# A change to a kernel

A Trainium2 kernel in raw Bass. Each change is traced through the code before it is run; then its result is given, and at the end why.

## The inputs

From the reference program:

~~~python
D_MODEL = 1024
BATCH = 1
SEQ = 512
DEPTH = 1
GRID_W = 64
CTX_LEN = 256
RET_HEADS = 4
RET_QK_DIM = 128
RET_V_DIM = 256
RET_CHUNK = 128
ROPE_THETA = 10000.0
RET_QK_W = RET_HEADS * RET_QK_DIM
RET_V_W = RET_HEADS * RET_V_DIM
SGU_GROUPS = 4
SGU_CHUNK = 128
SGU_WIDTH = 1024
N_EXPERTS = 16
EC_CAPACITY_FACTOR = 2
D_EXPERT = 1024
LN_EPS = 1e-6
DEEPNORM_ALPHA = (2.0 * DEPTH) ** 0.25
DEEPNORM_BETA = (8.0 * DEPTH) ** -0.25
IN_WIDTHS = (RET_QK_W, RET_QK_W, RET_V_W, RET_V_W, SGU_WIDTH, SGU_WIDTH, D_MODEL, D_MODEL)
IN_OFFSETS = tuple(sum(IN_WIDTHS[:i + 1]) for i in range(len(IN_WIDTHS) - 1))
D_IN = sum(IN_WIDTHS)
kernel_name = "hybrid_retention_sgu_ecmoe_dit"
~~~

The reference program's inputs, by name, type and shape:

~~~text
x: float32 [1, 512, 1024]
c: float32 [1, 1024]
ctx: float32 [1, 256, 1024]
c_ctx: float32 [1024]
w_ada: float32 [1, 1024, 6144]
b_ada: float32 [1, 6144]
w_in: float32 [1, 1024, 7168]
b_in: float32 [1, 7168]
ret_decay_f: float32 [1, 4]
ret_decay_b: float32 [1, 4]
ret_gn_w: float32 [1, 1024]
ret_gn_b: float32 [1, 1024]
sgu_ln_w: float32 [1, 1024]
sgu_ln_b: float32 [1, 1024]
sgu_w: float32 [1, 4, 128, 128]
sgu_b: float32 [1, 4, 128]
w_pa: float32 [1, 1024, 1024]
w_pb: float32 [1, 1024, 1024]
w_o: float32 [1, 1024, 1024]
b_o: float32 [1, 1024]
ln1_w: float32 [1, 1024]
ln1_b: float32 [1, 1024]
w_router: float32 [1, 1024, 16]
b_router: float32 [1, 16]
w_gate: float32 [1, 16, 1024, 1024]
w_up: float32 [1, 16, 1024, 1024]
w_down: float32 [1, 16, 1024, 1024]
ln2_w: float32 [1, 1024]
ln2_b: float32 [1, 1024]
~~~

## The kernel

This version passes the check below. Parts that the changes do not touch are left out, as marked.

~~~python
from contextlib import ExitStack
import numpy as np
import concourse.bass as bass
from concourse import mybir
F32 = mybir.dt.float32
F32R = mybir.dt.float32r
ALU = mybir.AluOpType
ACT = mybir.ActivationFunctionType
AX_X = mybir.AxisListType.X
P = 128
BANKS = 8
BANK = 512
# ... lines 13 to 24 left out
        self.number, self.bank, self.drainer = {}, {}, {}
        self.names, self.turn = [], 0
    def add(self, name, drainer, bank=None, banks=BANKS):
        if bank is None:
            bank = self.turn % banks
            self.turn = bank + 1
        self.number[name] = len(self.names) + 1
        self.bank[name], self.drainer[name] = bank, drainer
        self.names.append(name)
# ... lines 34 to 40 left out
def shape_constants(seq, heads_dim):
# ... lines 42 to 56 left out
    rope = np.stack([both, turn, both * scale, turn * scale], 1).astype(np.float32)
    return table, np.ascontiguousarray(rope.reshape(seq // P, P, 4, heads_dim))
def mixer_and_experts(nc, t):
    x_d, ctx_d, out_d = t["x"], t["ctx"], t["out"]
    _, SEQ, D = x_d.shape
    CTX = ctx_d.shape[1]
    HEADS = t["ret_decay_f"].shape[1]
    D_IN = t["w_in"].shape[2]
    NE = t["w_gate"].shape[1]
    FE = t["w_gate"].shape[3]
    DK = 128
    DV = t["ret_gn_w"].shape[1] // HEADS
    QW, VW = HEADS * DK, HEADS * DV
    GROUPS = t["sgu_w"].shape[1]
    T, C, K = SEQ // P, CTX // P, D // P
    CAP = CAPACITY_FACTOR * SEQ // NE
    PAIRS = NE // 2
    CHUNKS = 12
    assert (T, C, K, CAP, QW, VW, FE) == (4, 2, 8, 64, 512, 1024, 1024)
    OFF_Q, OFF_K, OFF_V = 0, QW, 2 * QW
    OFF_G = OFF_V + VW
    OFF_U, OFF_VS, OFF_GA, OFF_GB = OFF_G + VW, OFF_G + VW + D, OFF_G + VW + 2 * D, OFF_G + VW + 3 * D
    assert OFF_GB + D == D_IN
    w_in, w_pa, w_pb, w_o = (t[n][0] for n in ("w_in", "w_pa", "w_pb", "w_o"))
    GROUP_LIST = [("k", w_in, OFF_K), ("q", w_in, OFF_Q), ("v0", w_in, OFF_V), ("v1", w_in, OFF_V + 512),
# ... lines 82 to 86 left out
    ORDER = [g[0] for g in GROUP_LIST]
    number_of = {name: i for i, name in enumerate(ORDER)}
# ... lines 89 to 91 left out
    J = Jobs()
# ... lines 93 to 98 left out
    J.turn = 0
# ... lines 100 to 124 left out
    for half in range(2):
# ... lines 126 to 130 left out
    J.add("swT", "act")
    group_jobs("vs0")
    group_jobs("vs1")
    for half in range(2):
        group_jobs(f"u{half}")
        for c in range(4 * half, 4 * half + 4):
            J.add(("sp", c), "dve")
    for i in range(8):
# ... lines 139 to 149 stand in the diff
    raw_uses = [("ada", k) for k in range(K)]
    rows_left = [("row", n) for n in range(2 * K)]
    raw_uses += [(ORDER[0], 0), (ORDER[0], 1)]
    for gi, g in enumerate(ORDER):
        if gi + 1 < len(ORDER):
            raw_uses += [(ORDER[gi + 1], 0), (ORDER[gi + 1], 1)]
# ... lines 156 to 159 left out
    with ExitStack() as ctx:
        small_at = [SBUF_START]
        def small(name, shape, dt=F32):
# ... lines 163 to 167 left out
        def at(kib, name, shape, dt=F32):
            return nc.alloc_sbuf_tensor_at(name, list(shape), dt, offset=place(kib))
        def sem(name):
            return ctx.enter_context(nc.semaphore(name))
        ps = ctx.enter_context(nc.psum_tensor("banks", [P, BANKS, BANK], F32))
        ident_slots = small("ident_slots", [P, P + 64 + 4])
# ... lines 174 to 177 left out
        vec_rows = small("vec_rows", [80, P])
# ... lines 179 to 195 left out
        decay = small("decay", [P, 2 * HEADS])
        decay_w = small("decay_w", [P, 4, 2 * HEADS])
# ... lines 198 to 201 left out
        w_router = small("w_router_s", [P, K, NE])
        b_router = small("b_router_s", [NE, 1])
# ... lines 204 to 210 left out
        w_hi = at(32, "w_hi", [P, 2, 2048], F32R)
        w_lo = at(48, "w_lo", [P, 2, 2048], F32R)
        h_hi = at(64, "h_hi", [P, K, SEQ], F32R)
        h_lo = at(80, "h_lo", [P, K, SEQ], F32R)
        x_in = at(96, "x_in", [P, T + C, D])
# ... lines 216 to 220 left out
        tables = at(202, "tables", [P, 6 * P])
# ... lines 222 to 226 left out
        b_row = at(160, "b_row", [P, 2 * QW + VW])
        rope = at(168, "rope", [P, T, 4, DK])
# ... lines 229 to 246 left out
        mod_rows = at(152, "mod_rows", [P, 4 * D])
# ... lines 248 to 259 left out
        b_o = at(112, "b_o_s", [P, D])
        ln_rows = at(200, "ln_rows", [P, 2, D])
        ln_tmp = at(144, "ln_tmp", [P, 2, D])
        h2 = at(112, "h2", [P, T, D])
# ... lines 264 to 271 left out
        RING = 8
# ... lines 273 to 284 left out
        ln2_rows = at(64, "ln2_rows", [P, 2, D])
        raw_landed = [sem(f"raw_landed{i}") for i in range(RAW)]
        ring_landed = [sem(f"ring_landed{i}") for i in range(RING)]
        vec_landed = sem("vec_landed")
        x_landed = [sem(f"x_landed{i}") for i in range(T + C)]
        ident_landed = sem("ident_landed")
        tables_landed = sem("tables_landed")
        decay_landed = sem("decay_landed")
        b_row_landed = sem("b_row_landed")
        rope_landed = sem("rope_landed")
        router_landed = sem("router_landed")
# ... lines 296 to 301 left out
        b_o_landed = sem("b_o_landed")
        ln1_landed = sem("ln1_landed")
        ln2_landed = sem("ln2_landed")
# ... lines 305 to 314 left out
        ada_used = sem("ada_used")
# ... lines 316 to 318 left out
        hi_made = sem("hi_made")
        lo_made = sem("lo_made")
        half_used = sem("half_used")
        exp_in = sem("exp_in")
# ... lines 323 to 334 left out
        y_made = sem("y_made")
        rows_summed = sem("rows_summed")
        w_applied = sem("w_applied")
# ... lines 338 to 343 stand in the diff
        acc_scaled = sem("acc_scaled")
        h2_split = sem("h2_split")
        out_ready = sem("out_ready")
# ... lines 347 to 349 left out
        chunk_used = sem("chunk_used")
# ... lines 351 to 356 left out
        def wait_full(eng, job):
            eng.wait_ge(bank_full, J.full(job))
        def wait_drained(eng, job):
            eng.wait_ge(drained_by[J.drainer[job]], J.drained(job))
        def bank(job):
            return ps[:, J.bank[job], :]
        def last_job(g):
            return (g, T + C - 1) if g in WITH_CTX else (g, 3)
        def wait_raw(eng, use):
            n = raw_at[use]
# ... lines 367 to 372 stand in the diff
            if half == 0:
                eng.wait_ge(half_used, gi)
            else:
                wait_full(eng, last_job(ORDER[gi - 1]))
        vec = nc.vector
        act_e = nc.scalar
# ... lines 379 to 387 stand in the diff
                    was, was_part = raw_uses[n - RAW]
                    if was == "ada":
                        sp.wait_ge(ada_used, was_part + 1)
# ... lines 391 to 397 stand in the diff
                elif kind == "row":
                    k, side = part % K, part // K
                    sp.dma_start(slot, w_ada[k * P:(k + 1) * P, 2 * D * (1 + side):2 * D * (2 + side)])\
                        .then_inc(raw_landed[n % RAW], 16)
                else:
                    _, w, first = GROUP_LIST[number_of[kind]]
                    rows = w[part * 4 * P:(part + 1) * 4 * P, first:first + 512].rearrange("(k p) n -> p k n", p=P)
                    sp.dma_start(slot.rearrange("p (k n) -> p k n", k=4), rows).then_inc(raw_landed[n % RAW], 16)
            def load_chunk(i, c):
                pair, m = c // CHUNKS, c % CHUNKS
                for e in range(2):
                    sp.dma_start(ring[c % RING][:, e, :, :], expert_w[m // 4][4 * i + (2 * pair + e), m % 4])\
                        .then_inc(ring_landed[c % RING], 16)
            for c in range(2 * CHUNKS):
                if c == 0:
                    wait_full(sp, ("gb1", 3))
                    sp.wait_ge(ln1_landed, 32)
# ... lines 415 to 421 stand in the diff
                if c >= RING:
                    sp.wait_ge(chunk_used, c - RING + 1)
                load_chunk(0, c)
            with sp.Fori(1, PAIRS // 2) as i:
# ... lines 426 to 431 stand in the diff
                    sp.wait_ge(out_ready, i + 1)
                else:
                    sp.wait_ge(last_ready, 1)
                sp.dma_start(out_v[i], xa[:, i, :]).then_inc(stored, 16)
            sp.wait_ge(stored, 16 * T)
        @block.gpsimd
        def _(pool):
# ... lines 439 to 442 left out
            def rsqrt(out, var, n):
                turn[0] += 1
                pool.wait_ge(var_ready, turn[0])
                pool_e.tensor_scalar(out, var, LN_EPS, None, ALU.add).then_inc(eps_added, 1)
                pool.wait_ge(eps_added, turn[0])
# ... lines 448 to 453 stand in the diff
            pool.wait_ge(rows_zeroed, 1)
            pool.dma_start(mod_rows[0:1, :], t["b_ada"][:, 2 * D:6 * D]).then_inc(rows_started, 16)
            wait_full(pool, ("oT", 7))
            for j, row in enumerate((t["b_in"][0, OFF_VS:OFF_VS + D], t["sgu_ln_w"][0], t["sgu_ln_b"][0])):
                pool.dma_start(vs_rows[:, j, :], row.partition_broadcast(P)).then_inc(vs_rows_landed, 16)
# ... lines 459 to 465 left out
                    pool_e.tensor_tensor(vs_s[:, i - 1, :], vs_s[:, i - 1, :], vs_rows[:, 2, :], ALU.add)\
                        .then_inc(vs_made, 1)
# ... lines 468 to 476 stand in the diff
                rsqrt(l_rstd[:, 2 * i:2 * i + 1], l_moments[:, 2 * i, 1:2], 1)
            def h2_rsqrt(i):
# ... lines 479 to 482 left out
            def h2_shift(i):
                pool.wait_ge(sc_applied, i + 1)
                pool_e.tensor_tensor(h2[:, i, :], h2[:, i, :], mod_rows[:, D:2 * D], ALU.add).then_inc(h2_made, 1)
            pool.wait_ge(ln1_landed, 32)
            for i in range(T + 2):
                if i < T:
# ... lines 489 to 495 stand in the diff
            wait_full(pool, ("wo1", 3))
# ... lines 497 to 505 stand in the diff
                if i >= 1:
                    pool.wait_ge(w_applied, T + i)
                    pool_e.tensor_tensor(xa[:, i - 1, :], xa[:, i - 1, :], ln2_rows[:, 1, :], ALU.add)\
# ... lines 509 to 533 stand in the diff
            for i in range(T + C):
                for h in range(2):
                    wait_full(act, ("xT", i, h))
                    act_e.activation(xn_t[:, 4 * h:4 * h + 4, i * P:(i + 1) * P],
                                     bank(("xT", i, h)).rearrange("p (k n) -> p k n", k=4), ACT.Copy)\
                        .then_inc(act_drained, 1)
            def high_part(gi, half):
                use = (ORDER[gi], half)
                wait_raw(act, use)
                wait_weights_free(act, gi, half)
                act_e.activation(w_hi[:, half, :], raw_slot(use), ACT.Copy).then_inc(hi_made, 1)
            wait_full(act, "modrow")
            act_e.activation(mod_t[:, :], bank("modrow"), ACT.Copy).then_inc(act_drained, 1)
            wait_drained(act, "mod")
            wait_drained(act, ("xT", T + C - 1, 1))
            for k in range(K):
                if k >= 2:
                    act.wait_ge(h_split, k - 1)
# ... lines 552 to 560 stand in the diff
                act.wait_ge(exp_in, 2)
                act_e.activation(zeta[:, :, :], zeta_arg[:, :, :], ACT.Exp).then_inc(exp_out, 1)
                act.wait_ge(tables_landed, 16)
                for s in range(2):
                    for h in range(HEADS):
                        act_e.activation(xi[:, s, h, :], tables[:, (4 + s) * P:(5 + s) * P], ACT.Exp,
                                         scale=log_gamma[:, s * HEADS + h:s * HEADS + h + 1]).then_inc(exp_out, 1)
                for h in range(HEADS):
                    act_e.activation(mask[:, h, :], tables[:, 0:P], ACT.Exp,
# ... lines 570 to 572 left out
            def retention():
                def transposed(h):
                    for name, dst in (("qT", q_t), ("kT", k_t)):
                        wait_full(act, (name, h))
                        act_e.activation(dst[:, h % 2, :], bank((name, h)), ACT.Copy).then_inc(act_drained, 1)
                def first_state(h):
                    wait_full(act, ("kv0", h))
                    act_e.activation(state[:, :, 0, :], bank(("kv0", h)).rearrange("p (s v) -> p s v", s=2),
                                     ACT.Copy).then_inc(act_drained, 1)
# ... lines 582 to 584 left out
                for h in range(HEADS):
# ... lines 586 to 589 left out
                    for j in range(2):
                        wait_full(act, ("o", h, j))
                        act_e.activation(o_s[:, 2 * j:2 * j + 2, h * DV:(h + 1) * DV],
                                         bank(("o", h, j)).rearrange("p (n v) -> p n v", n=2),
                                         ACT.Copy).then_inc(act_drained, 1)
# ... lines 595 to 597 left out
            def drain(g):
                half = int(g[-1])
                for j in range(4):
# ... lines 601 to 605 left out
                    elif g in ("pa0", "pa1"):
                        act_e.activation(ya[:, c, :], bank((g, j)), ACT.Copy).then_inc(act_drained, 1)
                    elif g in ("pb0", "pb1"):
# ... lines 609 to 612 left out
                        act_e.activation(pb_s[:, j, :], bank((g, j)), ACT.Copy).then_inc(act_drained, 1)
# ... lines 614 to 618 left out
                    else:
# ... lines 620 to 623 left out
                        first = 48 if g.startswith("ga") else 56
                        act_e.activation(gate_s[:, n % 2, :], bank((g, j)), ACT.Sigmoid,
                                         bias=cols[:, first + c:first + c + 1]).then_inc(act_drained, 1)
            def gelu_vs(half):
                for i in range(T):
                    wait_drained(act, (f"vs{half}", i))
                    v = vs_s[:, i, half * 512:(half + 1) * 512]
                    act_e.activation(v, v, ACT.Gelu_apprx_tanh).then_inc(gelu_done, 1)
# ... lines 632 to 666 left out
            act.wait_ge(router_landed, 32)
# ... lines 668 to 674 left out
            wait_drained(act, "lgT")
            act_e.activation(logits[:, :, :], logits[:, :, :], ACT.Exp).then_inc(exp_out, 1)
            wait_full(act, "affT")
            act_e.activation(aff_t[:, :], bank("affT")[0:NE, :], ACT.Copy).then_inc(act_drained, 1)
            for i in range(T):
                act_e.activation(h2_hi[:, i, :], h2[:, i, :], ACT.Copy).then_inc(h2_copied, 1)
            for i in range(T):
                act_e.activation(xa[:, i, :], xa[:, i, :], ACT.Copy, scale=ALPHA).then_inc(acc_scaled, 1)
            def pair_of_experts(i, pair):
# ... lines 684 to 688 left out
                for h in range(2):
                    act.wait_ge(pair_full, full + (3 + h))
                    act_e.activation(xs[:, 4 * h:4 * h + 4, :], ps[:, 2 + h, :].rearrange("p (k n) -> p k n", k=4),
                                     ACT.Copy).then_inc(pair_act, 1)
                act.wait_ge(pair_full, full + 5)
                act_e.activation(sel_t[:, :], ps[:, 6, :], ACT.Copy).then_inc(pair_act, 1)
                act.wait_ge(chunk_used, 24 * i + (12 * pair + 4))
                for h in range(2):
                    act_e.activation(silu_s[:, h * 512:(h + 1) * 512], ps[:, h, :], ACT.Silu).then_inc(pair_act, 1)
                for h in range(2):
                    act.wait_ge(pair_full, full + (7 + h))
                    act_e.activation(hid_t[:, 4 * h:4 * h + 4, :], ps[:, 4 + h, :].rearrange("p (k n) -> p k n", k=4),
                                     ACT.Copy).then_inc(pair_act, 1)
# ... lines 702 to 711 left out
        def _(dve):
            steps = [0]
            def step(ins):
                steps[0] += 1
                ins.then_inc(dve_step, 1)
                dve.wait_ge(dve_step, steps[0])
# ... lines 718 to 724 left out
            def normalise(dst, src, mo, rs):
                groups_of_var[0] += 1
                dve.wait_ge(rstd_ready, groups_of_var[0])
                return vec.tensor_scalar(dst, src, mo[:, 0:1], rs, ALU.subtract, ALU.mult)
# ... lines 729 to 732 left out
            for i in range(T + C + 1):
                if i < T + C:
                    dve.wait_ge(x_landed[i], 16)
                    moments_of(x_in[:, i, :], stats[:, i, :, :], moments[:, i, :])
# ... lines 737 to 746 stand in the diff
                step(vec.reciprocal(s2, s))
                step(vec.tensor_tensor(s, y, s2, ALU.mult))
                step(vec.tensor_tensor(s2, s, s, ALU.mult))
                step(vec.tensor_scalar(q, s2, 1.0 / 17.0, None, ALU.mult))
                for n in (15, 13, 11, 9, 7, 5, 3):
                    step(vec.scalar_tensor_tensor(q, q, 1.0 / n, s2, ALU.add, ALU.mult))
                step(vec.scalar_tensor_tensor(q, q, 1.0, s, ALU.add, ALU.mult))
                step(vec.tensor_scalar(s, decay[:, :], 0.0, None, ALU.min))
                step(vec.scalar_tensor_tensor(log_gamma[:, :], q, -2.0, s, ALU.mult, ALU.add))
# ... lines 756 to 759 left out
                ins.then_inc(exp_in, 1)
# ... lines 761 to 763 left out
            def masks():
# ... lines 765 to 769 left out
                step(vec.tensor_tensor(back, back, tri_b, ALU.mult))
                vec.tensor_tensor(mask[:, :, :], mask[:, :, :], back, ALU.add).then_inc(masks_made, 1)
            wait_full(dve, "mod")
            step(vec.tensor_tensor(mod[:, :, :].rearrange("p (j b) x -> p b j x", b=4),
                                   bank("mod").rearrange("p (b j x n) -> p b j x n", b=4, j=4, x=2)[:, :, :, :, 0],
                                   cols[:, 16:32].rearrange("p (j b) -> p b j", b=4).unsqueeze(3)
                                   .broadcast_to([P, 4, 4, 2]), ALU.add))
            vec.tensor_scalar(mod[:, 8:16, :], mod[:, 8:16, :], 1.0, None, ALU.add).then_inc(dve_drained, 1)
            def low_part(gi, half):
# ... lines 779 to 785 stand in the diff
                return vec.tensor_tensor(lo, src, hi, ALU.subtract)
            for k in range(K):
                dve.wait_ge(h_made, 2 * k + 2)
                vec.tensor_copy(h_hi[:, k, :], h_tmp[:, k % 2, 0:SEQ])
                step(vec.tensor_copy(hc_hi[:, k, :], h_tmp[:, k % 2, SEQ:]))
# ... lines 791 to 799 stand in the diff
                    if g == "k":
                        dst = k_s[:, j, :] if j < T else kc_s[:, j - T, :]
                        row = b_row[:, OFF_K:OFF_K + QW]
                    elif g == "q":
                        dst, row = q_s[:, j, :], b_row[:, OFF_Q:OFF_Q + QW]
                    else:
                        lo = 512 * int(g[1])
                        dst = v_s[:, j, lo:lo + 512] if j < T else vc_s[:, j - T, lo:lo + 512]
                        row = b_row[:, OFF_V + lo:OFF_V + lo + 512]
                    wait_full(dve, (g, j))
                    vec.tensor_tensor(dst, bank((g, j)), row, ALU.add).then_inc(dve_drained, 1)
            def turn(z, which, g):
                dve.wait_ge(rope_landed, 16)
# ... lines 813 to 826 left out
            def weigh_keys(h):
                cut = slice(h * DK, (h + 1) * DK)
# ... lines 829 to 907 left out
                    vec.scalar_tensor_tensor(acc, raw_slot(("row", m)), cols[:, k:k + 1], acc,
                                             ALU.mult, ALU.add).then_inc(rows_summed, 1)
            def gate_retention(half):
                for j in range(4):
# ... lines 912 to 914 left out
                    vec.tensor_tensor(ya[:, c, :], ya[:, c, :], gate_s[:, c % 2, :], ALU.mult).then_inc(gated, 1)
# ... lines 916 to 921 left out
            def vs_normalised():
                for i in range(T + 1):
# ... lines 924 to 926 left out
                    if i >= 1:
                        v = vs_s[:, i - 1, :]
                        step(normalise(v, v, v_moments[:, i - 1, :], v_rstd[:, i - 1:i]))
                        vec.tensor_tensor(v, v, vs_rows[:, 1, :], ALU.mult).then_inc(vs_scaled, 1)
            def gated_spatial(c):
# ... lines 932 to 935 left out
                wait_full(dve, ("sp", c))
# ... lines 937 to 940 left out
                wait_drained(dve, ("sp", c))
# ... lines 942 to 944 left out
            def mixed(half):
                for j in range(4):
# ... lines 947 to 955 left out
                    vec.tensor_tensor(y_lo[:, c, :], prod[:, c % 2, :], y_hi[:, c, :], ALU.subtract).then_inc(y_made, 1)
            def residual():
                dve.wait_ge(b_o_landed, 16)
                wait_drained(dve, ("row", 7))
# ... lines 960 to 964 left out
            def mixed_out(g, i):
                half = int(g[-1])
                cut = slice(half * 512, (half + 1) * 512)
                wait_full(dve, (g, i))
                vec.tensor_tensor(ln_tmp[:, i % 2, cut], bank((g, i)), mod_rows[:, cut], ALU.mult)\
                    .then_inc(dve_drained, 1)
                wait_drained(dve, (g, i))
                step(vec.tensor_tensor(xa[:, i, cut], xa[:, i, cut], ln_tmp[:, i % 2, cut], ALU.add))
            def ln_stats(n, src):
                moments_of(src, l_stats[:, n, :, :], l_moments[:, n, :])
            def ln_bias(n):
                groups_of_var[0] += 1
                dve.wait_ge(rstd_ready, groups_of_var[0])
                vec.scalar_tensor_tensor(l_nmr[:, n:n + 1], l_moments[:, n, 0:1], -1.0, l_rstd[:, n:n + 1],
                                         ALU.mult, ALU.mult).then_inc(nmr_made, 1)
            def ln1_scaled(i):
                dve.wait_ge(ln1_landed, 32)
                dve.wait_ge(normed, LATE.index(2 * i) + 1)
# ... lines 983 to 989 stand in the diff
                if gi + 1 < len(ORDER):
                    low_part(gi + 1, 0)
# ... lines 992 to 1000 left out
                    gate_retention(int(g[-1]))
                if g in ("gb0", "gb1"):
# ... lines 1003 to 1010 stand in the diff
                    log_gammas()
                    turn(k_s, 1, "k")
                if g == "q":
# ... lines 1014 to 1022 left out
                if g == "vs1":
                    vs_normalised()
                if g in ("u0", "u1"):
# ... lines 1026 to 1032 stand in the diff
                    ln_stats(2 * i, xa[:, i, :])
                if 1 <= i <= T:
                    dve.wait_ge(b_applied, i)
# ... lines 1036 to 1044 left out
            wait_full(dve, "lgT")
            lg = bank("lgT")[:, 0:T * NE].rearrange("p (t e) -> p t e", t=T)
            step(vec.tensor_reduce(soft[:, 0, :], lg, AX_X, ALU.max))
            vec.tensor_tensor(logits[:, :, :], lg, soft[:, 0, :].unsqueeze(2).broadcast_to([P, T, NE]),
                              ALU.subtract).then_inc(dve_drained, 1)
# ... lines 1050 to 1052 left out
            vec.tensor_tensor(aff[:, :, :], logits[:, :, :], soft[:, 2, :].unsqueeze(2).broadcast_to([P, T, NE]),
                              ALU.mult).then_inc(exp_in, 1)
# ... lines 1055 to 1062 left out
            vec.tensor_scalar(rank[:, :], rank[:, :], -1.0, None, ALU.add).then_inc(exp_in, 1)
# ... lines 1064 to 1068 left out
            def expert_outputs(i, pair):
# ... lines 1070 to 1078 left out
                dve.wait_ge(chunk_used, 24 * i + (12 * pair + 8))
                for h in range(2):
                    dve.wait_ge(pair_act, act_side + (6 + h))
                    vec.tensor_tensor(hid[:, h * 512:(h + 1) * 512], ps[:, 2 + h, :],
                                      silu_s[:, h * 512:(h + 1) * 512], ALU.mult).then_inc(pair_dve, 1)
                dve.wait_ge(chunk_used, 24 * i + (12 * pair + 12))
                dve.wait_ge(pair_dve, own + 4)
                for h in range(2):
                    cut = slice(h * 512, (h + 1) * 512)
                    vec.scalar_tensor_tensor(ye[:, cut], ps[:, 6 + h, :], gate_col[:, 0:1],
                                             mod_rows[:, 3 * D + h * 512:3 * D + (h + 1) * 512],
                                             ALU.mult, ALU.mult).then_inc(pair_dve, 1)
                for h in range(2):
                    cut = slice(h * 512, (h + 1) * 512)
                    dve.wait_ge(pair_act, act_side + (10 + h))
                    vec.tensor_tensor(ye_lo[:, cut], ye[:, cut], ye_hi[:, cut], ALU.subtract).then_inc(pair_dve, 1)
# ... lines 1095 to 1110 left out
            dve.wait_ge(ln2_landed, 32)
            for i in range(T + 1):
                if i < T:
                    for h in range(2):
                        add_outputs(PAIRS // 2 - 1, 1, 2 * i + h)
                    dve.wait_ge(pair_dve, 16 * (PAIRS - 1) + 8 + 2 * (i + 1))
# ... lines 1117 to 1122 left out
            step(ln2_scaled(T - 1))
            vec.tensor_tensor(xa[:, T - 1, :], xa[:, T - 1, :], ln2_rows[:, 1, :], ALU.add).then_inc(last_ready, 1)
        @block.tensor
        def _(pe):
            mm, flip = nc.tensor.matmul, nc.tensor.transpose
            def begin(job):
# ... lines 1129 to 1135 stand in the diff
            wait_drained(pe, "cols")
            pe.wait_ge(c_spread, 1)
            def modulation(k):
                wait_raw(pe, ("ada", k))
                w = raw_slot(("ada", k))
# ... lines 1141 to 1143 left out
                ins.then_inc(ada_used, 1)
# ... lines 1145 to 1156 left out
            pe.wait_ge(ada_used, K)
# ... lines 1158 to 1163 left out
            def product(job, a_hi, a_lo, b_hi, b_lo, first, last):
                o = bank(job)
                mm(o, a_hi, b_hi, start=first, stop=False)
                mm(o, a_hi, b_lo, start=False, stop=False)
                return mm(o, a_lo, b_hi, start=False, stop=last)
            def group(g, hi, lo, ready=None):
# ... lines 1170 to 1178 stand in the diff
                        for j, job in enumerate(jobs):
                            if k == 0:
                                begin(job)
                            cut = slice(j * P, (j + 1) * P)
                            if g in WIDE:
                                ins = product(job, w[0][:, cut], w[1][:, cut], hi[:, k, :], lo[:, k, :],
# ... lines 1185 to 1187 left out
                            else:
                                cut = slice((j - T) * P, (j - T + 1) * P)
# ... lines 1190 to 1208 left out
            def states(h):
                pe.wait_ge(kz_made, h + 1)
                wait_drained(pe, ("v1", T + C - 1))
                cut = slice(h * DV, (h + 1) * DV)
# ... lines 1213 to 1226 left out
                for n in range(T):
                    cut = slice(n * P, (n + 1) * P)
                    ins = mm(bank(("sc", h))[:, cut], k_t[:, h % 2, cut], q_t[:, h % 2, cut], start=True, stop=True)
                ins.then_inc(bank_full, 1)
            def outputs(h):
                wait_drained(pe, ("sc", h))
                pe.wait_ge(q_made, h + 1)
                for j in range(2):
                    begin(("o", h, j))
                    for n in (2 * j, 2 * j + 1):
                        o = bank(("o", h, j))[:, (n % 2) * DV:(n % 2 + 1) * DV]
                        cut = slice(n * P, (n + 1) * P)
# ... lines 1239 to 1291 left out
            group("pb1", s_hi, s_lo)
# ... lines 1293 to 1295 left out
            def out_tile(g, j, half):
                cut = slice(j * P, (j + 1) * P)
                for k in range(4 * half, 4 * half + 4):
# ... lines 1299 to 1327 stand in the diff
                        ins = flip(bank(("h2T", i, h))[:, k * P:(k + 1) * P],
                                   h2[:, i, (4 * h + k) * P:(4 * h + k + 1) * P], ident)
                    ins.then_inc(bank_full, 1)
                begin(("lg", i))
                for k in range(K):
                    if k % 4 == 0:
                        wait_drained(pe, ("h2T", i, k // 4))
                    ins = mm(bank(("lg", i))[0:NE, 0:P], w_router[:, k, :], h2_t[:, i % 2, k, :],
# ... lines 1336 to 1338 left out
            for i in range(T):
                wait_drained(pe, ("lg", i))
# ... lines 1341 to 1343 left out
            pe.wait_ge(exp_in, 3)
# ... lines 1345 to 1348 left out
            pe.wait_ge(exp_in, 4)
# ... lines 1350 to 1353 left out
            def pair_of_experts(i, pair):
# ... lines 1355 to 1374 left out
                def expert_product(first_chunk, first_bank, operand, ready):
                    for c in range(first_chunk, first_chunk + 4):
                        g = CHUNKS * pair + c
                        pe.wait_ge(ring_landed[g % RING], 96 * i + 32 * (g // RING + 1))
# ... lines 1379 to 1388 left out
                        ins.then_inc(chunk_used, 1)
# ... lines 1390 to 1414 left out
def kernel(**inputs):
# ... lines 1416 to 1424 left out
    shape_table, rope = shape_constants(seq, 128)
# ... lines 1426 to 1432 left out
~~~

## The check

Each version is built for the chip and then run in the instruction-level simulator with its race detector on. The run must end, and the outputs must be finite and agree with the reference within bounds. A version can fail by a data race, a semaphore race, a deadlock, NaN or inf, wrong values, a read of memory that it has not written, or a refusal by the build. The simulator fills memory that was never written with NaN and refuses most reads of bytes that still belong to an earlier tile.

## Change 1, to the kernel above

~~~diff
--- before.py
+++ after.py
@@ -139,11 +139,12 @@
         J.add(("row", i), "act")
     for g in ("pb0", "gb0", "pb1", "gb1", "wo0", "wo1"):
         group_jobs(g)
+    early = [J.bank["wo0", j] for j in range(T)]
     for i in range(T):
         for h in range(2):
-            J.add(("h2T", i, h), "act")
-        J.add(("lg", i), "act")
-    J.add("lgT", "dve")
+            J.add(("h2T", i, h), "act", bank=early[h])
+        J.add(("lg", i), "act", bank=early[2 + i % 2])
+    J.add("lgT", "dve", bank=early[0])
     J.add("affT", "act")
     J.add("posT", "dve")
     RAW = 3
@@ -338,6 +339,7 @@
         b_applied = sem("b_applied")
         sc_applied = sem("sc_applied")
         h2_made = sem("h2_made")
+        h2_last = sem("h2_last")
         nmr_made = sem("nmr_made")
         normed = sem("normed")
         h2_copied = sem("h2_copied")
@@ -367,6 +369,8 @@
             eng.wait_ge(raw_landed[n % RAW], 16 * (n // RAW + 1))
         def raw_slot(use):
             return raw[:, raw_at[use] % RAW, :]
+        def parts(gi, half):
+            return 4 * (half + 1) if gi == 0 else K + 2 * (gi - 1) + half + 1
         def wait_weights_free(eng, gi, half):
             if gi == 0:
                 return
@@ -379,9 +383,17 @@
         pool_e = nc.gpsimd
         block = ctx.enter_context(nc.Block())
         expert_w = [t[n].rearrange("l e (c k p) f -> (l e) c p k f", k=2, p=P) for n in ("w_gate", "w_up", "w_down")]
+        VECTORS = ((0, t["c"][0]), (8, t["c_ctx"]), (16, t["b_ada"][0, 0:2 * D]), (32, t["b_in"][0, OFF_G:OFF_G + 2 * D]),
+                   (48, t["b_in"][0, OFF_GA:OFF_GA + 2 * D]), (64, t["ret_gn_w"][0]), (72, t["ret_gn_b"][0]))
+        def load_vectors(eng, vectors):
+            for first, v in vectors:
+                n = v.shape[0] // P
+                eng.dma_start(vec_rows[first:first + n, :], v.rearrange("(r n) -> r n", n=P)).then_inc(vec_landed, 16)
         @block.sync
         def _(sp):
             w_ada = t["w_ada"][0]
+            sp.dma_start(ident_slots[:, :], t["shape_table"][:, 0:P + 68]).then_inc(ident_landed, 16)
+            load_vectors(sp, VECTORS[:4])
             for n, use in enumerate(raw_uses):
                 kind, part = use
                 if n >= RAW:
@@ -391,7 +403,7 @@
                     elif was == "row":
                         sp.wait_ge(rows_summed, was_part + 1)
                     else:
-                        sp.wait_ge(lo_made, 2 * number_of[was] + was_part + 1)
+                        sp.wait_ge(lo_made, parts(number_of[was], was_part))
                 slot = raw_slot(use)
                 if kind == "ada":
                     sp.dma_start(slot, w_ada[part * P:(part + 1) * P, 0:2 * D]).then_inc(raw_landed[n % RAW], 16)
@@ -415,7 +427,8 @@
                 if c == 3:
                     wait_full(sp, ("wo1", 3))
                 if c == 6:
-                    sp.wait_ge(h2_made, T)
+                    sp.wait_ge(h2_made, T - 1)
+                    sp.wait_ge(h2_last, 1)
                 if c == 7:
                     sp.wait_ge(h2_split, T)
                     wait_full(sp, ("h2T", T - 1, 1))
@@ -426,6 +439,9 @@
                 for c in range(2 * CHUNKS):
                     sp.wait_ge(chunk_used, 2 * CHUNKS * i + (c - RING + 1))
                     load_chunk(i, c)
+            sp.wait_ge(chunk_used, CHUNKS * PAIRS - RING + 1)
+            for j, row in enumerate((t["ln2_w"][0], t["ln2_b"][0])):
+                sp.dma_start(ln2_rows[:, j, :], row.partition_broadcast(P)).then_inc(ln2_landed, 16)
             out_v = out_d.rearrange("b (t p) d -> (b t) p d", p=P)
             for i in range(T):
                 if i < T - 1:
@@ -448,6 +464,15 @@
                 pool_e.tensor_tensor(out, out, powers[:, 0:n], ALU.pow).then_inc(rstd_ready, 1)
             for i in range(T + C):
                 rsqrt(rstd[:, i:i + 1], moments[:, i, 1:2], 1)
+            pool.wait_ge(ada_used, K - 2)
+            pool.dma_start(tables[:, :], t["shape_table"][:, P + 68:]).then_inc(tables_landed, 16)
+            pool.dma_start(decay[:, 0:HEADS], t["ret_decay_f"][0].partition_broadcast(P)).then_inc(decay_landed, 16)
+            pool.dma_start(decay[:, HEADS:], t["ret_decay_b"][0].partition_broadcast(P)).then_inc(decay_landed, 16)
+            pool.dma_start(b_row[:, :], t["b_in"][0, 0:OFF_G].partition_broadcast(P)).then_inc(b_row_landed, 16)
+            pool.dma_start(rope[:, :, :, :].rearrange("p t a d -> p t (a d)"),
+                           t["rope"].rearrange("t p a d -> p t (a d)")).then_inc(rope_landed, 16)
+            pool.dma_start(w_router[:, :, :], t["w_router"][0].rearrange("(k p) e -> p k e", p=P)).then_inc(router_landed, 16)
+            pool.dma_start(b_router[:, :], t["b_router"].rearrange("o e -> e o")).then_inc(router_landed, 16)
             rsqrt(o_rstd[:, :], o_moments[:, :, 1], T * HEADS)
             wait_full(pool, ("oT", 3))
             pool_e.memset(mod_rows[:, :], 0.0).then_inc(rows_zeroed, 1)
@@ -468,9 +493,10 @@
             pool.wait_ge(vs_made, T)
             pool.dma_start(sgu_b[:, :, :].rearrange("p g q -> p (g q)"),
                            t["sgu_b"][0].rearrange("g q -> (g q)").partition_broadcast(P)).then_inc(sgu_b_landed, 16)
+            wait_full(pool, ("pb1", 3))
+            pool.dma_start(b_o[:, :], t["b_o"][0].partition_broadcast(P)).then_inc(b_o_landed, 16)
             pool.wait_ge(y_made, K)
             pool.dma_start(xa[:, :, :], x_d[0].rearrange("(t p) d -> p t d", p=P)).then_inc(xa_landed, 16)
-            pool.dma_start(b_o[:, :], t["b_o"][0].partition_broadcast(P)).then_inc(b_o_landed, 16)
             for j, row in enumerate((t["ln1_w"][0], t["ln1_b"][0])):
                 pool.dma_start(ln_rows[:, j, :], row.partition_broadcast(P)).then_inc(ln1_landed, 16)
             def ln1_rsqrt(i):
@@ -489,7 +515,7 @@
                     ln1_rsqrt(i)
                 if 1 <= i <= T:
                     h2_rsqrt(i - 1)
-                if i >= 2:
+                if 2 <= i <= T:
                     h2_shift(i - 2)
                 if i < T:
                     ln1_bias(i)
@@ -497,9 +523,6 @@
             for i in range(T):
                 pool.wait_ge(h2_copied, i + 1)
                 pool_e.tensor_tensor(h2_lo[:, i, :], h2[:, i, :], h2_hi[:, i, :], ALU.subtract).then_inc(h2_split, 1)
-            pool.wait_ge(chunk_used, CHUNKS * PAIRS - RING + 1)
-            for j, row in enumerate((t["ln2_w"][0], t["ln2_b"][0])):
-                pool.dma_start(ln2_rows[:, j, :], row.partition_broadcast(P)).then_inc(ln2_landed, 16)
             pool.wait_ge(ln2_landed, 32)
             for i in range(T):
                 rsqrt(l_rstd[:, 2 * T + i:2 * T + i + 1], l_moments[:, 2 * T + i, 1:2], 1)
@@ -509,25 +532,11 @@
                         .then_inc(out_ready, 1)
         @block.scalar
         def _(act):
-            pieces = ((0, t["c"][0]), (8, t["c_ctx"]), (16, t["b_ada"][0, 0:2 * D]), (32, t["b_in"][0, OFF_G:OFF_G + 2 * D]),
-                      (48, t["b_in"][0, OFF_GA:OFF_GA + 2 * D]), (64, t["ret_gn_w"][0]), (72, t["ret_gn_b"][0]))
-            for first, v in pieces:
-                n = v.shape[0] // P
-                act.dma_start(vec_rows[first:first + n, :], v.rearrange("(r n) -> r n", n=P)).then_inc(vec_landed, 16)
-            act.dma_start(x_in[:, 0, :], x_d[0, 0:P, :]).then_inc(x_landed[0], 16)
-            act.dma_start(ident_slots[:, :], t["shape_table"][:, 0:P + 68]).then_inc(ident_landed, 16)
-            for i in range(1, T + C):
+            load_vectors(act, VECTORS[4:])
+            for i in range(T + C):
                 src = x_d[0, i * P:(i + 1) * P, :] if i < T else ctx_d[0, (i - T) * P:(i - T + 1) * P, :]
                 act.dma_start(x_in[:, i, :], src).then_inc(x_landed[i], 16)
-            act.dma_start(tables[:, :], t["shape_table"][:, P + 68:]).then_inc(tables_landed, 16)
-            act.dma_start(decay[:, 0:HEADS], t["ret_decay_f"][0].partition_broadcast(P)).then_inc(decay_landed, 16)
-            act.dma_start(decay[:, HEADS:], t["ret_decay_b"][0].partition_broadcast(P)).then_inc(decay_landed, 16)
-            act.dma_start(b_row[:, :], t["b_in"][0, 0:OFF_G].partition_broadcast(P)).then_inc(b_row_landed, 16)
-            act.dma_start(rope[:, :, :, :].rearrange("p t a d -> p t (a d)"),
-                          t["rope"].rearrange("t p a d -> p t (a d)")).then_inc(rope_landed, 16)
-            act.dma_start(w_router[:, :, :], t["w_router"][0].rearrange("(k p) e -> p k e", p=P)).then_inc(router_landed, 16)
-            act.dma_start(b_router[:, :], t["b_router"].rearrange("o e -> e o")).then_inc(router_landed, 16)
-            act.wait_ge(vec_landed, 16 * len(pieces))
+            act.wait_ge(vec_landed, 16 * len(VECTORS))
             act_e.activation(vec_rows[0:16, :], vec_rows[0:16, :], ACT.Silu).then_inc(silu_c, 1)
             wait_full(act, "cols")
             act_e.activation(cols[:, :], bank("cols")[:, 0:80], ACT.Copy).then_inc(act_drained, 1)
@@ -552,9 +561,10 @@
                 for j, (lo, hi) in enumerate(((0, SEQ), (SEQ, SEQ + CTX))):
                     act_e.activation(h_tmp[:, k % 2, lo:hi], xn_t[:, k, lo:hi], ACT.Identity,
                                      scale=mod[:, 8 + k, j:j + 1], bias=mod[:, k, j:j + 1]).then_inc(h_made, 1)
-                if k == 2:
-                    high_part(0, 0)
-            high_part(0, 1)
+                if k % 4 == 0:
+                    wait_raw(act, (ORDER[0], k // 4))
+                cut = slice((k % 4) * 512, (k % 4 + 1) * 512)
+                act_e.activation(w_hi[:, k // 4, cut], raw_slot((ORDER[0], k // 4))[:, cut], ACT.Copy).then_inc(hi_made, 1)
             def exps():
                 act.wait_ge(exp_in, 1)
                 act_e.activation(decay_w[:, 1, :], decay_w[:, 0, :], ACT.Exp).then_inc(exp_out, 1)
@@ -737,10 +747,10 @@
                 if i >= 1:
                     normalise(x_in[:, i - 1, :], x_in[:, i - 1, :], moments[:, i - 1, :],
                               rstd[:, i - 1:i]).then_inc(x_normed, 1)
-            dve.wait_ge(decay_landed, 32)
-            step(vec.tensor_scalar(decay_w[:, 2, :], decay[:, :], -1.0, None, ALU.mult))
-            vec.tensor_tensor(decay_w[:, 0, :], decay[:, :], decay_w[:, 2, :], ALU.min).then_inc(exp_in, 1)
             def log_gammas():
+                dve.wait_ge(decay_landed, 32)
+                step(vec.tensor_scalar(decay_w[:, 2, :], decay[:, :], -1.0, None, ALU.mult))
+                vec.tensor_tensor(decay_w[:, 0, :], decay[:, :], decay_w[:, 2, :], ALU.min).then_inc(exp_in, 1)
                 dve.wait_ge(exp_out, 1)
                 y, s, s2, q = (decay_w[:, j, :] for j in (1, 2, 3, 0))
                 step(vec.tensor_scalar(s, y, 2.0, None, ALU.add))
@@ -779,7 +789,7 @@
                 use = (ORDER[gi], half)
                 wait_raw(dve, use)
                 wait_weights_free(dve, gi, half)
-                dve.wait_ge(hi_made, 2 * gi + half + 1)
+                dve.wait_ge(hi_made, parts(gi, half))
                 vec.tensor_tensor(w_lo[:, half, :], raw_slot(use), w_hi[:, half, :], ALU.subtract).then_inc(lo_made, 1)
             def split(hi, lo, src):
                 step(vec.tensor_copy(hi, src))
@@ -791,9 +801,12 @@
                 vec.tensor_tensor(h_lo[:, k, :], h_tmp[:, k % 2, 0:SEQ], h_hi[:, k, :], ALU.subtract)
                 vec.tensor_tensor(hc_lo[:, k, :], h_tmp[:, k % 2, SEQ:], hc_hi[:, k, :], ALU.subtract)\
                     .then_inc(h_split, 1)
-                if k == 2:
-                    low_part(0, 0)
-            low_part(0, 1)
+                cut = slice((k % 4) * 512, (k % 4 + 1) * 512)
+                if k % 4 == 0:
+                    wait_raw(dve, (ORDER[0], k // 4))
+                dve.wait_ge(hi_made, k + 1)
+                vec.tensor_tensor(w_lo[:, k // 4, cut], raw_slot((ORDER[0], k // 4))[:, cut], w_hi[:, k // 4, cut],
+                                  ALU.subtract).then_inc(lo_made, 1)
             def add_bias(g):
                 dve.wait_ge(b_row_landed, 16)
                 for j in range(T + (C if g in WITH_CTX else 0)):
@@ -983,7 +996,12 @@
                 vec.tensor_tensor(xa[:, i, :], xa[:, i, :], ln_rows[:, 0, :], ALU.mult).then_inc(w_applied, 1)
             def h2_scaled(i):
                 dve.wait_ge(normed, LATE.index(2 * i + 1) + 1)
-                vec.tensor_tensor(h2[:, i, :], h2[:, i, :], mod_rows[:, 2 * D:3 * D], ALU.mult).then_inc(sc_applied, 1)
+                ins = vec.tensor_tensor(h2[:, i, :], h2[:, i, :], mod_rows[:, 2 * D:3 * D], ALU.mult)
+                if i < T - 1:
+                    ins.then_inc(sc_applied, 1)
+                else:
+                    step(ins)
+                    vec.tensor_tensor(h2[:, i, :], h2[:, i, :], mod_rows[:, D:2 * D], ALU.add).then_inc(h2_last, 1)
             for gi, g in enumerate(ORDER):
                 if g == "g0":
                     o_moments_made()
@@ -1003,8 +1021,6 @@
                     mixed(int(g[-1]))
                 if g == "wo0":
                     residual()
-                    for i in range(T - 1):
-                        mixed_out(g, i)
                 if gi + 1 < len(ORDER) and g != "v1":
                     low_part(gi + 1, 1)
                 if g == "k":
@@ -1026,7 +1042,8 @@
                     for c in range(4 * int(g[1]), 4 * int(g[1]) + 4):
                         gated_spatial(c)
                 if g == "wo0":
-                    mixed_out(g, T - 1)
+                    for i in range(T):
+                        mixed_out(g, i)
             for i in range(T + 2):
                 if i < T:
                     mixed_out("wo1", i)
@@ -1129,7 +1146,7 @@
                 if J.before(job):
                     wait_drained(pe, J.before(job))
             pe.wait_ge(ident_landed, 16)
-            pe.wait_ge(vec_landed, 16 * 7)
+            pe.wait_ge(vec_landed, 16 * len(VECTORS))
             pe.wait_ge(silu_c, 1)
             begin("cols")
             flip(bank("cols")[:, 0:80], vec_rows[:, :], ident[0:80, 0:80]).then_inc(bank_full, 1)
@@ -1170,9 +1187,12 @@
                 gi = number_of[g]
                 jobs = [(g, j) for j in range(4 + (C if g in WITH_CTX else 0))]
                 for half in range(2):
-                    pe.wait_ge(lo_made, 2 * gi + half + 1)
+                    if gi:
+                        pe.wait_ge(lo_made, parts(gi, half))
                     for kk in range(4):
                         k = 4 * half + kk
+                        if gi == 0:
+                            pe.wait_ge(lo_made, k + 1)
                         if ready:
                             ready(k)
                         w = [x[:, half, kk * 512:(kk + 1) * 512] for x in (w_hi, w_lo)]
@@ -1299,29 +1319,32 @@
                     w = [x[:, half, (k % 4) * 512:(k % 4 + 1) * 512] for x in (w_hi, w_lo)]
                     ins = product((g, j), y_hi[:, k, cut], y_lo[:, k, cut], w[0], w[1], k == 0, k == K - 1)
                 return ins
-            pe.wait_ge(lo_made, 2 * number_of["wo0"] + 1)
+            pe.wait_ge(lo_made, parts(number_of["wo0"], 0))
             for k in range(4):
                 y_ready(k)
             for j in range(T):
                 begin(("wo0", j))
                 ins = out_tile("wo0", j, 0)
             ins.then_inc(half_used, 1)
-            pe.wait_ge(lo_made, 2 * number_of["wo0"] + 2)
+            pe.wait_ge(lo_made, parts(number_of["wo0"], 1))
             for k in range(4, K):
                 y_ready(k)
             for j in range(T):
                 out_tile("wo0", j, 1).then_inc(bank_full, 1)
-            pe.wait_ge(lo_made, 2 * number_of["wo1"] + 1)
+            pe.wait_ge(lo_made, parts(number_of["wo1"], 0))
             for j, half in ((0, 0), (1, 0), (0, 1), (1, 1), (2, 0), (2, 1), (3, 0), (3, 1)):
                 if half == 0:
                     begin(("wo1", j))
                     out_tile("wo1", j, 0)
                 else:
-                    pe.wait_ge(lo_made, 2 * number_of["wo1"] + 2)
+                    pe.wait_ge(lo_made, parts(number_of["wo1"], 1))
                     out_tile("wo1", j, 1).then_inc(bank_full, 1)
             pe.wait_ge(router_landed, 32)
             for i in range(T):
-                pe.wait_ge(h2_made, i + 1)
+                if i < T - 1:
+                    pe.wait_ge(h2_made, i + 1)
+                else:
+                    pe.wait_ge(h2_last, 1)
                 for h in range(2):
                     begin(("h2T", i, h))
                     for k in range(4):
~~~

### Trace

1. Hunks in order.
- J: h2T, lg and lgT pinned to the wo0 banks.
- New semaphore `h2_last`; new `parts` for the `lo_made`/`hi_made` counts.
- `VECTORS`/`load_vectors`: ident_slots and four vector pieces on SP, three pieces on ACT.
- SP raw reuse count; SP gate at c==6; ln2_rows load moved from Pool to SP.
- Pool: tables, decay, b_row, rope and router loads after `ada_used`; b_o load earlier; last h2_shift dropped.
- ACT: startup DMAs removed, group 0 high parts cut into eight.
- DVE: first decay ops moved into log_gammas, group 0 low parts cut into eight, last h2 shift added, wo0 drains placed after low_part.
- PE: counts through `parts`, h2_last.

2. Banks. `add` with a bank given leaves `turn` alone. From wo0's first bank b, wo0 holds b..b+3 and wo1 b+4..b+7 (mod 8), taking group_jobs as four turn-assigned jobs. h2T(i,0) gets b, h2T(i,1) b+1, lg(i) b+2+i%2, lgT b. `turn` then gives affT bank b and posT b+1. Is each reuse guarded? `begin` waits for `J.before(job)`; its body is left out, and is taken as the previous job of the same bank. h2T(0,0) waits for wo0,0 (DVE), h2T(1,0) for h2T(0,0) (ACT), lg(0) for wo0,2, lg(2) for lg(0). lgT follows h2T(3,0), already drained for the router product. affT follows lgT: PE's `exp_in` 3 comes from aff, which follows the lgT drain in DVE program and semaphore order. No two engines share a bank unguarded there.

3. Do the drain counts still match? Job order is unchanged: wo0, wo1, h2T/lg, lgT, affT, posT. DVE now drains wo0 0..3 consecutively, then wo1. ACT drains each h2T and then lg by the same names. The counts hold.

4. Does moving the wo0 drains make a cycle? DVE at wo0: residual, `low_part(gi + 1, 1)`, then four mixed_out. That low_part waits for wo0,3 full. PE's wo0 begins wait for the jobs four groups' slots back in the eight-bank rotation (pb1), and its `lo_made` wait for half 1 was met one group earlier. PE finishes wo0 with none of it drained. wo1 uses gb1's banks. No cycle; ln_tmp writes remain separated by `step`.

5. `parts`: group 0 gives 4 and 8; gi=1 gives 9 and 10; gi=2 gives 11 and 12. Increments: eight in the k loop, then one per low_part. hi_made has the same count. SP use n=11 reuses the slot of (k,0), n=8, and waits for lo_made 4, which follows DVE's fourth slice read; each DVE slice waited for `hi_made` k+1, covering ACT's read too. n=12 waits for 8. Any lo_made wait in left-out lines cannot be checked.

6. Group 0 by hand. ACT k=0: two h_tmp writes, raw n=8 waited for, w_hi[:,0,0:512], hi_made 1. DVE k=0: h_made 2, splits, hi_made 1, lo_made 1. PE waits for lo_made 1 and reads columns 0:512. At k=4: raw n=9, half 1, cut 0:512, lo_made 5, and PE k=4 waits for 5. At k=7: cut 1536:2048, lo_made 8. Circularity? ACT k=2 waits for h_split 1, which precedes DVE's hi_made 1 wait; ACT has already issued that increment. Raw n=8 needs ada_used 6, and n=9 needs 7, both complete before "mod" is drained. This closes. Slices of raw `(k n)` and of the PE operand agree.

7. log_gammas now does the decay ops before waiting for exp_out 1. ACT's exps waits for exp_in 1 and then exp_in 2. If ACT calls exps before a high part that DVE needs earlier, is that a new hang? The exp_in 2 wait sits in the same function and was already met only from log_gammas, so any such placement would have hung before. decay_w[:,2] is stepped before it is read; decay_w[:,0] is rewritten as q only after exp_out 1.

8. Startup loads. vec_landed receives 4+3 increments of 16 from two queues. Both waiters ask for 112, the full sum, so completion order is irrelevant. The pieces cover rows 0..79. ident_landed keeps its single increment.

9. Pool loads. Pool finishes its T+C rsqrt turns, then waits for ada_used 6, which PE reaches without these tensors. The constants have landed semaphores read downstream: decay 32, b_row 16, rope 16, tables 16, router 32. b_row at 160..168 KiB overlaps mod_rows at 152..168, but the memset comes after `wait_full(pool, ("oT", 3))`, past the DVE bias reads that feed it. The destinations were previously written with no gate at all, so nothing earlier owned them. Casts or transposes are absent; the 4-byte b_router runs are slow but legal.

10. b_o at 112..116 KiB is written after pb1,3 full rather than after y_made K. What could be live there: prod, pb_s, gate_s, ya or y. Those allocations are left out. The gate fits a tile last read by `group("pb1", s_hi, s_lo)`, and residual waits for b_o_landed. No printed line shows a conflict.

11. h2 tail. Pool runs h2_shift at i=2,3,4, i.e. tiles 0..2, so h2_made ends at 3 and sc_applied reaches 3. DVE tile 3: the multiply passes uncounted through `step(ins)`, so the same-engine read-after-write has its semaphore, which the Trainium skill's VectorE page requires; then the add gives h2_last 1. PE waits for h2_made 1,2,3 and then h2_last. ACT's h2_hi copies follow affT full, and Pool's h2_lo follows h2_copied, so both follow h2_last. An unseen `h2_made` T wait would hang; none is printed after the diff.

12. SP c==6: h2_made 3 comes in Pool order after ln1_bias(3) (i=3) and h2_rsqrt(3), which precedes h2_shift(2) at i=4. h2_last covers tile 3. The old coverage is retained.

13. ln2_rows: SP waits for chunk_used 96-8+1=89 after issuing chunk 95. Chunk 88 is slot 0, and ln2_rows takes 8 KiB at 64. PE needs nothing further from SP to reach 89, so it proceeds; both readers wait for 32. The gate equals the old one.

14. The riskiest new access is the earlier b_o write; its closing line is `wait_full(pool, ("pb1", 3))`, if the tile beneath is pb1's operand. Next come unseen users of the changed counts. Printed lines give no fault, so the forecast is a pass.

Verdict before the run: it passes the check (chance of passing: 84 in 100).

### Result

The version passed the check.

## Why change 1 passed

A near version failed with a semaphore race:

~~~text
SemaphoreRace: SP (I-169) waits for semaphore $111 vec_landed >= 16, which can be met by Activation (I-740) (incremented it to 16) and also by Activation (I-745) (incremented it to 96): on hardware the wait may pass after either.
~~~

From that version to this one:

~~~diff
--- before.py
+++ after.py
@@ -384,9 +384,15 @@
         block = ctx.enter_context(nc.Block())
         expert_w = [t[n].rearrange("l e (c k p) f -> (l e) c p k f", k=2, p=P) for n in ("w_gate", "w_up", "w_down")]
+        VECTORS = ((0, t["c"][0]), (8, t["c_ctx"]), (16, t["b_ada"][0, 0:2 * D]), (32, t["b_in"][0, OFF_G:OFF_G + 2 * D]),
+                   (48, t["b_in"][0, OFF_GA:OFF_GA + 2 * D]), (64, t["ret_gn_w"][0]), (72, t["ret_gn_b"][0]))
+        def load_vectors(eng, vectors):
+            for first, v in vectors:
+                n = v.shape[0] // P
+                eng.dma_start(vec_rows[first:first + n, :], v.rearrange("(r n) -> r n", n=P)).then_inc(vec_landed, 16)
         @block.sync
         def _(sp):
             w_ada = t["w_ada"][0]
             sp.dma_start(ident_slots[:, :], t["shape_table"][:, 0:P + 68]).then_inc(ident_landed, 16)
-            sp.wait_ge(vec_landed, 16)
+            load_vectors(sp, VECTORS[:4])
             for n, use in enumerate(raw_uses):
                 kind, part = use
@@ -527,13 +533,9 @@
         @block.scalar
         def _(act):
-            pieces = ((0, t["c"][0]), (8, t["c_ctx"]), (16, t["b_ada"][0, 0:2 * D]), (32, t["b_in"][0, OFF_G:OFF_G + 2 * D]),
-                      (48, t["b_in"][0, OFF_GA:OFF_GA + 2 * D]), (64, t["ret_gn_w"][0]), (72, t["ret_gn_b"][0]))
-            for first, v in pieces:
-                n = v.shape[0] // P
-                act.dma_start(vec_rows[first:first + n, :], v.rearrange("(r n) -> r n", n=P)).then_inc(vec_landed, 16)
+            load_vectors(act, VECTORS[4:])
             for i in range(T + C):
                 src = x_d[0, i * P:(i + 1) * P, :] if i < T else ctx_d[0, (i - T) * P:(i - T + 1) * P, :]
                 act.dma_start(x_in[:, i, :], src).then_inc(x_landed[i], 16)
-            act.wait_ge(vec_landed, 16 * len(pieces))
+            act.wait_ge(vec_landed, 16 * len(VECTORS))
             act_e.activation(vec_rows[0:16, :], vec_rows[0:16, :], ACT.Silu).then_inc(silu_c, 1)
             wait_full(act, "cols")
@@ -1145,5 +1147,5 @@
                     wait_drained(pe, J.before(job))
             pe.wait_ge(ident_landed, 16)
-            pe.wait_ge(vec_landed, 16 * 7)
+            pe.wait_ge(vec_landed, 16 * len(VECTORS))
             pe.wait_ge(silu_c, 1)
             begin("cols")
~~~

The likeliest place to break was the startup count `vec_landed`. It now receives increments from two queues: four transfers by `load_vectors(sp, VECTORS[:4])` and three by `load_vectors(act, VECTORS[4:])`, each adding 16. Nothing orders their completions, so a partial count names no particular transfer. The two waits printed in the passing version, on ACT and on PE, are `wait_ge(vec_landed, 16 * len(VECTORS))`, which is 112, the full sum. That value needs all seven transfers, in whatever order they land.

The near version issued all seven from ACT and had SP `sp.wait_ge(vec_landed, 16)` before its weight loads. The message says that this wait can be met by I-740 (count 16) and also by I-745 (count 96). The differing lines remove exactly that wait and let SP issue four of the loads itself. The message decides that a partial wait which different increments can meet is a semaphore race. The Trainium skill's DMA page supports it: transfers in flight on one semaphore mix their engine increments, and completion is not FIFO per issuing engine. In the near version that wait only delayed SP's loads, so chip damage from it is unlikely (not run).

The trace in hindsight. The forecast was right. Step 8 decided it: 4+3 increments of 16, and both waiters ask for 112. Step 1's "startup DMAs removed" is false for ACT: the `x_in` loads and three vector loads stay. Step 4's "four groups' slots back" is false: eight banks are two groups of four, which does give pb1. The other counts hold on recounting, among them `parts` 4, 8, 9, 10, `ada_used` 6 and 7, and `chunk_used` 89. Step 10 rested on left-out allocations, steps 2 and 3 on the left-out bodies of `before` and `group_jobs`, and step 5 left unseen `lo_made` waits open. The pass settles these doubts for the simulator only.

To carry over. When loads that share one semaphore, with nothing to order them, are split over queues or given a new waiter, check that every wait asks for the sum of all transfers that may be in flight; a smaller value does not say which transfer landed.
